# A change to a kernel

A Trainium2 kernel in Tile for eight cores. Each change is traced through the code before it is run; then its result is given, and at the end why.

## The inputs

From the reference program:

~~~python
D_MODEL = 1024
BATCH = 1
SEQ = 1024
DEPTH = 2
N_MIXERS = 4
GROUP_W = D_MODEL // N_MIXERS
CONV_K = 31
S5_CH = 16
S5_GROUPS = GROUP_W // S5_CH
S5_STATE = 64
SHORT_K = 3
DA_HEADS = 4
DA_VDIM = GROUP_W // DA_HEADS
DA_QKDIM = DA_VDIM // 2
ROT_DIM = DA_QKDIM // 4
ROPE_THETA = 500000.0
Q_BLOCK = 128
FFN_HIDDEN = -(-8 * D_MODEL // (3 * 256)) * 256
IN_CONF = 2 * GROUP_W
IN_S5 = GROUP_W
IN_SC = 3 * GROUP_W
IN_DA = 3 * GROUP_W
OFF_S5 = IN_CONF
OFF_SC = OFF_S5 + IN_S5
OFF_DA = OFF_SC + IN_SC
IN_TOTAL = OFF_DA + IN_DA
DEEPNORM_ALPHA = (2.0 * DEPTH) ** 0.25
DEEPNORM_BETA = (8.0 * DEPTH) ** -0.25
LN_EPS = 1e-5
kernel_name = "hybrid_parallel_mixer_encoder"
~~~

The reference program's inputs, by name, type and shape, before any split over the cores:

~~~text
x: bfloat16 [1, 1024, 1024]
w_in: bfloat16 [2, 1024, 2304]
w_out: bfloat16 [2, 1024, 1024]
conf_dw_w: bfloat16 [2, 31, 256]
conf_dw_b: bfloat16 [2, 256]
conf_ln_g: bfloat16 [2, 256]
conf_ln_b: bfloat16 [2, 256]
s5_a_re: bfloat16 [2, 2, 16, 64]
s5_a_im: bfloat16 [2, 2, 16, 64]
s5_log_step: bfloat16 [2, 2, 16]
s5_b_re: bfloat16 [2, 2, 16, 64, 16]
s5_b_im: bfloat16 [2, 2, 16, 64, 16]
s5_c_re: bfloat16 [2, 2, 16, 16, 64]
s5_c_im: bfloat16 [2, 2, 16, 16, 64]
s5_d: bfloat16 [2, 256]
s5_w_glu: bfloat16 [2, 256, 256]
s5_b_glu: bfloat16 [2, 256]
sc_conv_w: bfloat16 [2, 3, 256]
da_lq1: bfloat16 [2, 32]
da_lk1: bfloat16 [2, 32]
da_lq2: bfloat16 [2, 32]
da_lk2: bfloat16 [2, 32]
da_subln_g: bfloat16 [2, 64]
ln1_g: bfloat16 [2, 1024]
ln1_b: bfloat16 [2, 1024]
w_ffn1: bfloat16 [2, 1024, 2816]
w_ffn3: bfloat16 [2, 1024, 2816]
w_ffn2: bfloat16 [2, 2816, 1024]
ln2_g: bfloat16 [2, 1024]
ln2_b: bfloat16 [2, 1024]
~~~

## The kernel

This version passes the check below. Parts that the changes do not touch are left out, as marked.

~~~python
import math
from contextlib import nullcontext
import ml_dtypes
import numpy as np
import concourse.bass as bass
from concourse import mybir
from concourse.replica_groups import get_cc_xor_peer_info
A = mybir.AluOpType
F = mybir.ActivationFunctionType
X = mybir.AxisListType.X
BF = mybir.dt.bfloat16
F32 = mybir.dt.float32
DEPTH = 2
ALPHA = (2.0 * DEPTH) ** 0.25
EPS = 1e-5
GROUPS = [list(range(8))]
FCH = [(0, 512), (512, 512), (1024, 512), (1536, 512), (2048, 512), (2560, 256)]
C_ID, C_AL, C_PM, C_ON, C_EB, C_J31, C_J3, C_MK, C_END = 0, 128, 256, 384, 512, 752, 799, 830, 846
def input_shard_spec():
    return {}
def _const_table():
    t = np.zeros((128, C_END), np.float32)
# ... lines 23 to 42 left out
        pos = 8.0 * np.arange(128) + r
# ... lines 44 to 66 left out
def _body(tc, nc, ins, outs, pid, cst_d, rope_d, sb, sb2, ring, psb, pso, psa):
    class Pin:
        def __init__(self, eng):
            self.eng, self.on = eng, False
        def __getattr__(self, nm):
            f = getattr(self.eng, nm)
            def call(*a, **k):
                r = f(*a, **k)
                return tc.keep_in_program_order(r) if self.on and nm != "dma_start" else r
            return call
    V, S, G = Pin(nc.vector), Pin(nc.scalar), nc.gpsimd
    class PE:
        pin = False
        def matmul(self, *a, **k):
            r = nc.tensor.matmul(*a, **k)
            return tc.keep_in_program_order(r) if self.pin else r
        def transpose(self, *a, **k):
            r = nc.tensor.transpose(*a, **k)
            return tc.keep_in_program_order(r) if self.pin else r
    T = PE()
    def bank(shape, dt=F32):
        return psb.tile(shape, dt, name="bank", tag="bank")
    def bank_a(shape, dt=F32):
        return psa.tile(shape, dt, name="acc", tag="acc")
    def bank2(shape, dt=F32):
        return psb.tile(shape, dt, name="st", tag="st")
    wq = []
    def wdma(out, in_):
        d = nc.sync.dma_start(out=out, in_=in_)
        if len(wq) >= 2:
            tc.add_manual_dep(
                d.ins, wq[-2].ins.name,
                mybir.DependencyInfo(mybir.DependencyClass.Sync, mybir.DependencyReason.DATA),
                reason="pace",
            )
        wq.append(d)
    cst = sb.tile([128, C_END], BF, name="cst")
    S.dma_start(out=cst[:], in_=cst_d[:, :])
    xr = sb.tile([128, 1024], BF, name="xr", tag="xh")
# ... lines 106 to 109 left out
    ident = cst[:, C_ID:C_ID + 128]
# ... lines 111 to 114 left out
    def ebig(j):
        return cst[0:16, C_EB + (7 - j) * 16:C_EB + (7 - j) * 16 + 128]
    def load_wi(l):
        wi = sb.tile([128, 8, 2304], BF, name="wi", tag="wi")
        src = ins["w_in"][l].rearrange("(k p) e -> p k e", p=128)
        for c0, c1 in ((1792, 2048), (1536, 1792), (2048, 2304), (0, 256), (256, 512), (512, 768),
                       (768, 1024), (1024, 1280), (1280, 1536)):
            wdma(wi[:, :, c0:c1], src[:, :, c0:c1])
        return wi
    def load_wo(l):
        wg = sb.tile([128, 2, 256], BF, name="wg", tag="wg")
        wdma(wg[:], ins["s5_w_glu"][l].rearrange("(t p) e -> p t e", p=128))
        wo = sb.tile([128, 6, 1024], BF, name="wo", tag="wo")
        src = ins["w_out"][l, 0:768].rearrange("(t p) e -> p t e", p=128)
        for t in (0, 2, 4):
            wdma(wo[:, t:t + 2, :], src[:, t:t + 2, :])
        wod = sb.tile([64, 4, 1024], BF, name="wod", tag="wod")
        wdma(wod[:], ins["w_out"][l, 768:1024].rearrange("(h e) d -> e h d", h=4))
        return wg, wo, wod
    def load_chunk(l, f):
        o, w = FCH[f]
        w1 = ring.tile([128, 8, 512], BF, name="w1", tag="w1")
        w3 = ring.tile([128, 8, 512], BF, name="w3", tag="w3")
        w2 = ring.tile([128, 4, 1024], BF, name="w2", tag="w2")
        s1 = ins["w_ffn1"][l].rearrange("(k p) e -> p k e", p=128)
        s3 = ins["w_ffn3"][l].rearrange("(k p) e -> p k e", p=128)
        s2 = ins["w_ffn2"][l].rearrange("(j p) e -> p j e", p=128)
        for dst, src in ((w1, s1), (w3, s3)):
            for h in range(0, 8, 4):
                wdma(dst[:, h:h + 4, 0:w], src[:, h:h + 4, o:o + w])
        n = w // 128
        for h in range(0, n, 2):
            wdma(w2[:, h:h + 2, :], s2[:, o // 128 + h:o // 128 + h + 2, :])
        return w1, w3, w2
    wi0 = load_wi(0)
    rope = sb.tile([128, 256], F32, name="rope")
    S.dma_start(out=rope[:], in_=rope_d[bass.ds(pid, 1)].rearrange("o p c -> (o p) c"))
    an = sb.tile([8, 3, 128], BF, name="an")
    for i, nm in enumerate(("s5_a_re", "s5_a_im")):
        S.dma_start(out=an[:, i, 0:64], in_=ins[nm].rearrange("l d (t g) n -> g (l d t) n", t=2)[bass.ds(pid, 1)].rearrange("o a n -> (o a) n"))
    ls = sb.tile([8, 1], BF, name="ls")
    S.dma_start(out=ls[:], in_=ins["s5_log_step"].rearrange("l d (t g) -> g (l d t)", t=2)[bass.ds(pid, 1)].rearrange("o (a u) -> (o a) u", u=1))
    cn = sb.tile([16, 2, 8, 64], BF, name="cn", tag="r2")
    bn = sb.tile([64, 2, 8, 16], BF, name="bn")
# ... lines 159 to 162 left out
    cw = sb.tile([31, 2, 2, 16], BF, name="cw")
    sw = sb.tile([3, 2, 2, 16], BF, name="sw")
    for l in range(DEPTH):
        G.dma_start(out=cw[:, l], in_=ins["conf_dw_w"][l].rearrange("k (t g p) -> g k t p", t=2, g=8)[bass.ds(pid, 1)].rearrange("o k t p -> (o k) t p"))
        G.dma_start(out=sw[:, l], in_=ins["sc_conv_w"][l].rearrange("k (t g p) -> g k t p", t=2, g=8)[bass.ds(pid, 1)].rearrange("o k t p -> (o k) t p"))
    lq = sb.tile([1, 4, 64], BF, name="lq")
    for i, nm in enumerate(("da_lq1", "da_lq2", "da_lk1", "da_lk2")):
        G.dma_start(out=lq[:, i, :], in_=ins[nm].rearrange("l (o d) -> o (l d)", o=1))
    sd = sb.tile([16, 4], BF, name="sd")
    prow = sb.tile([128, 128], BF, name="prow")
    V.memset(prow[:], 0.0)
    onesf = sb.tile([128, 128], F32, name="onesf")
    V.memset(onesf[:], 1.0)
    ones1 = onesf[0:1, :]
    magic = sb.tile([128, 1], F32, name="magic")
    V.memset(magic[:], 12582912.0)
    nmagic = sb.tile([128, 1], F32, name="nmagic")
    V.memset(nmagic[:], -12582912.0)
    mhalf = sb.tile([128, 4], F32, name="mhalf")
    V.memset(mhalf[:], -0.5)
    vsrc = sb.tile([128, 8, 65], BF, name="vsrc")
    V.memset(vsrc[:], 1.0)
    qkd = sb.tile([128, 8, 192], BF, name="qkd")
    V.memset(qkd[64:128, :, :], 0.0)
    V.memset(qkd[64:65, :, 0:128], 1.0)
    Q = [sb.tile([128, 8, 64], BF, name=f"Q{c}") for c in range(2)]
    V.memset(Q[0][:], 0.0)
    V.memset(Q[1][:], 0.0)
    mt = sb.tile([128, 8, 65], BF, name="mt")
    V.memset(mt[:], 0.0)
    yc = sb.tile([128, 4, 128], BF, name="yc")
    ys = sb.tile([128, 4, 128], BF, name="ys")
    V.memset(yc[:], 0.0)
    V.memset(ys[:], 0.0)
    cio = sb.tile([128, 128], F32, name="cio")
    V.tensor_tensor_scan(cio[:], onesf[:], onesf[:], -1.0, op0=A.mult, op1=A.add)
    def load_small():
        nc.sync.dma_start(out=sd[:], in_=ins["s5_d"].rearrange("l (t g p) -> g p (l t)", t=2, g=8)[bass.ds(pid, 1)].rearrange("o p a -> (o p) a"))
        for i, nm in enumerate(("ln1_g", "ln1_b", "ln2_g", "ln2_b")):
            nc.sync.dma_start(out=prow[16 * i:16 * i + 16, :], in_=ins[nm].rearrange("l (k p) -> (l k) p", p=128))
        for i, nm in enumerate(("conf_dw_b", "conf_ln_g", "conf_ln_b", "s5_b_glu")):
            nc.sync.dma_start(out=prow[64 + 4 * i:68 + 4 * i, :], in_=ins[nm].rearrange("l (k p) -> (l k) p", p=128))
        nc.sync.dma_start(out=prow[80:82, 0:64], in_=ins["da_subln_g"][:, :])
    def transpose8(src, gcol=None, bcol=None):
# ... lines 207 to 209 left out
        dst = sb2.tile([128, 8, 128], BF, name="xT", tag="xT")
# ... lines 211 to 221 left out
    T.pin = V.on = S.on = True
    xT = transpose8(xr)
    def prep_rows(pbank):
        ptp = pbank([128, 128], BF)
        T.transpose(ptp[:], prow[:], ident)
        prt = sb.tile([128, 128], F32, name="prt")
        V.tensor_copy(prt[:], ptp[:])
        hbg = sb.tile([128, 4], F32, name="hbg")
        V.tensor_scalar(hbg[:], prt[:, 76:80], 0.5, None, op0=A.mult)
        subg = sb.tile([64, 2], F32, name="subg")
        for l in range(DEPTH):
            li = 0.8 - 0.6 * math.exp(-0.3 * l)
            V.tensor_scalar(subg[:, l:l + 1], prt[0:64, 80 + l:81 + l], 1.0 - li, None, op0=A.mult)
        return prt, hbg, subg
    def pt_(nm, shape, dt=F32):
        return sb.tile(shape, dt, name=nm, tag=nm)
    def tt(E, o, a, b, op):
        E.tensor_tensor(o, a, b, op=op)
    scratch = {}
    def new_scratch(E, *parts):
        scratch[E] = parts
    def cmul(orr, oi, ar, ai, br, bi, shape, E=None):
        E = E or V
        sz = int(np.prod(shape[1:]))
        def tv(i):
            v = scratch[E][i][:, 0:sz]
            if len(shape) == 3:
                return v.rearrange("p (a b) -> p a b", a=shape[1])
            if len(shape) == 4:
                return v.rearrange("p (a b c) -> p a b c", a=shape[1], b=shape[2])
            return v
# ... lines 253 to 258 left out
    MAGIC = 12582912.0
    def reduce_(out, k, x, tmp):
        G.tensor_scalar(k, x, 1.0 / (2 * math.pi), MAGIC, op0=A.mult, op1=A.add)
        G.tensor_scalar(k, k, MAGIC, None, op0=A.subtract)
        G.tensor_scalar(tmp, k, -6.28125, None, op0=A.mult)
        G.tensor_scalar(k, k, -0.0019353071795864769, None, op0=A.mult)
        G.tensor_tensor(out, tmp, x, op=A.add)
        G.tensor_tensor(out, out, k, op=A.add)
    class Prep:
        W = 8
        def __init__(self, pf):
            self.pf = pf
            self.ap = pt_("ap", [128, 3, 8])
            self.sc = pt_("sc", [128, 18, 8])
            self.r8 = pt_("r8", [128, 8])
        def mul(self, o, a, b):
            tt(V, o, a, b, A.mult)
        def first(self):
            mul, ap, r8 = self.mul, self.ap, self.r8
            V.tensor_copy(an[:, 0:2, 64:128], an[:, 0:2, 0:64])
            V.tensor_copy(an[:, 2, :], ls[:].broadcast_to([8, 128]))
            pa = self.pf[:, 0:24].rearrange("p (i w) -> p i w", i=3)
            for i in range(3):
                T.matmul(pa[:, i, :], lhsT=an[:, i, :], rhs=ident[0:8, 0:8], start=True, stop=True)
            V.tensor_copy(ap[:], pa)
# ... lines 284 to 302 left out
        def sines(self):
            rr, sn, sh = (self.sc[:, i, :] for i in range(4, 7))
            S.activation(sn, rr, F.Sin)
            S.activation(sh, rr, F.Sin, scale=0.5)
        def trig(self, l, pool, tag):
            d, r8 = P[l], self.r8
            ct, st = pt_("ct", [128, 4, 128]), pt_("st", [128, 4, 128])
            an_ = pool.tile([128, 4, 128], F32, name=tag, tag=tag)
            d["ct"], d["st"] = ct, st
            for a in range(4):
                if a == 2:
                    yield
                S.activation(st[:, a, :], cio[:], F.Copy, scale=r8[:, 4 * l + a:4 * l + a + 1])
            yield
            V.tensor_scalar(ct[:], st[:], 1.0 / (2 * math.pi), MAGIC, op0=A.mult, op1=A.add)
            V.tensor_scalar(ct[:], ct[:], MAGIC, None, op0=A.subtract)
            V.scalar_tensor_tensor(an_[:], ct[:], -6.28125, st[:], op0=A.mult, op1=A.add)
            V.scalar_tensor_tensor(an_[:], ct[:], -0.0019353071795864769, an_[:], op0=A.mult, op1=A.add)
            V.tensor_scalar(an_[:], an_[:], 3.1415925, -3.1415925, op0=A.min, op1=A.max)
            yield
            S.activation(st[:], an_[:], F.Sin)
            d["sin"] = S.activation(ct[:], an_[:], F.Sin, scale=0.5)
        def cosine(self, l):
            ct = P[l]["ct"]
            S.activation(ct[:], ct[:], F.Square)
            S.activation(ct[:], ct[:], F.Identity, bias=onesf[:, 0:1], scale=-2.0)
        def c_stack(self, pb):
            pcn = pb[0:64, 160:416].rearrange("p (i c) -> p i c", i=2)
            for i in range(2):
                for a in range(8):
                    T.matmul(pcn[:, i, a * 16:a * 16 + 16], lhsT=cn[:, i, a, :], rhs=ident[0:16, 0:16], start=True, stop=True)
            cc = pt_("cc", [128, 2, 8, 16])
            ccf = cc[:].rearrange("p i a q -> p i (a q)")
            S.copy(ccf[0:64], pcn)
            S.mul(ccf[64:128, 0], pcn[:, 1], -1.0)
            S.copy(ccf[64:128, 1], pcn[:, 0])
            self.cc = cc
        def b_stack(self):
            bs = pt_("bs", [128, 2, 8, 16])
            S.copy(bs[0:64], bn[:])
            S.copy(bs[64:128, 0], bn[:, 1])
            S.mul(bs[64:128, 1], bn[:, 0], -1.0)
            self.bs = bs
        def lam(self):
            le = self.le
            lam0 = pt_("lam0", [1, 2])
            for l in range(DEPTH):
                li = 0.8 - 0.6 * math.exp(-0.3 * l)
                V.scalar_tensor_tensor(lam0[:, l:l + 1], le[:, 1, 1, l:l + 1], -li, le[:, 1, 0, l:l + 1], op0=A.add, op1=A.subtract)
            self.lam0 = lam0
        def lam_row(self):
            lam0, pl = self.lam0, self.pf[:, 24:26]
            T.matmul(pl, lhsT=ones1, rhs=lam0[:], start=True, stop=True)
            nlam = pt_("nlam", [128, 2])
            V.tensor_copy(nlam[:], pl)
            for l in range(DEPTH):
                P[l]["nlam"] = nlam[:, l:l + 1]
        def abar(self):
# ... lines 361 to 376 left out
            PA = pt_("PA", [128, 2, 9, 8])
# ... lines 378 to 394 left out
        def powers(self):
            Ar, Ai = self.Ar, self.Ai
            cmul(Ar[:, 2, :], Ai[:, 2, :], Ar[:, 1, :], Ai[:, 1, :], Ar[:, 1, :], Ai[:, 1, :], [128, 8])
            for (o, s_, m, w) in ((3, 1, 2, 2), (5, 1, 4, 4)):
                shp = [128, w, 8]
                cmul(Ar[:, o:o + w, :], Ai[:, o:o + w, :], Ar[:, s_:s_ + w, :], Ai[:, s_:s_ + w, :],
                     Ar[:, m, :].unsqueeze(1).broadcast_to(shp), Ai[:, m, :].unsqueeze(1).broadcast_to(shp), shp)
        def b_bar(self):
            bs = self.bs
            bb = pt_("bb", [128, 2, 8, 16])
            shp = [128, 8, 16]
            cmul(bb[:, 0], bb[:, 1], bs[:, 0], bs[:, 1], self.fr.unsqueeze(2).broadcast_to(shp),
                 self.fi.unsqueeze(2).broadcast_to(shp), shp)
            bbb = pt_("bbb", [128, 8, 16], BF)
            S.copy(bbb[:], bb[:, 0])
            self.bb, self.bbb = bb, bbb
        def conv_a(self, l, pf):
            self.wts = []
            for (w, K, J, n0, o, nm) in ((cw, 31, C_J31, 47, 0, "MC"), (sw, 3, C_J3, 31, 94, "MS")):
                pw = pf[0:16, o:o + 2 * n0].rearrange("p (t n) -> p t n", t=2)
                for t in range(2):
                    T.matmul(pw[:, t, :], lhsT=w[:, l, t, :], rhs=cst[0:K, J:J + n0], start=True, stop=True)
                wts = pt_("wts" + nm, [16, 2, n0], BF)
                S.copy(wts[:], pw)
                self.wts.append(wts)
        def conv_b(self, l, pf):
            for (wts, nb, o, nm) in zip(self.wts, (40, 24), (0, 94), ("MC", "MS")):
                pws = pf[:, o:o + 2 * nb].rearrange("p (t n) -> p t n", t=2)
                for j in range(8):
                    T.matmul(pws, lhsT=ebig(j), rhs=wts[:, :, 7 - j:7 - j + nb], start=j == 0, stop=j == 7)
                wsb = pt_("wsb" + nm, [128, 2 * nb])
                S.copy(wsb[:], pws.rearrange("p t b -> p (t b)"))
                M = pt_(nm, [128, 2, nb, 16], BF)
                tt(G, M[:].rearrange("p t b q -> p (t b) q"), wsb[:].unsqueeze(2).broadcast_to([128, 2 * nb, 16]),
                   mask16.unsqueeze(1).broadcast_to([128, 2 * nb, 16]), A.mult)
                P[l][nm] = M
        def expand(self, l, which, dr, E):
            d = P[l]
            if which == "wt":
                if dr == 0:
                    d["wt"] = sb.tile([128, 2, 4, 8, 16], BF, name="wt", tag="wt")
# ... lines 436 to 450 left out
        def decay(self, l):
            rho = pt_("rho", [128, 4, 128])
            S.copy(rho[:], self.rho8[:, 4 * l:4 * l + 4].unsqueeze(2).broadcast_to([128, 4, 128]))
            V.memset(rho[:, :, 0:1], 0.0)
            P[l]["rho"] = rho
        def vec(self, l, Ew, Ev):
            self.cosine(l)
            self.decay(l)
            for which, E in (("wt", Ew), ("vv", Ev)):
                for dr in range(2):
                    self.expand(l, which, dr, E)
        def mat(self, l, pbank):
            d, bbb = P[l], self.bbb
            vv, wt = d["vv"], d["wt"]
            wri = pt_("wri", [128, 2, 4, 128], BF)
            for i in range(2):
                ptw = pbank([128, 4, 128], BF)
                for a in range(4):
                    T.transpose(ptw[:, a, :], wt[:, i, a].rearrange("p j q -> p (j q)"), ident)
                S.copy(wri[:, i], ptw[:])
            d["wri"] = wri
        def skip(self, l, pbank):
            d, bbb, vv = P[l], self.bbb, P[l]["vv"]
            kall = pt_("kall", [16, 2, 240], BF)
            pk = pbank([16, 2, 240])
            for t in range(2):
                vf = vv[:, 0, t].rearrange("p s q -> p (s q)")
                vb = vv[:, 0, 2 + t].rearrange("p s q -> p (s q)")
                T.matmul(pk[:, t, 0:128], lhsT=bbb[:, 4 * l + 2 + t, :], rhs=vb[:, 16:144], start=True, stop=False, skip_group_check=True)
                T.matmul(pk[:, t, 112:128], lhsT=bbb[:, 4 * l + t, :], rhs=vf[:, 0:16], start=False, stop=False, skip_group_check=True)
                T.matmul(pk[:, t, 128:240], lhsT=bbb[:, 4 * l + t, :], rhs=vf[:, 16:128], start=False, stop=True, skip_group_check=True)
            sdf = pt_("sdf", [16, 4])
            V.tensor_copy(sdf[:], sd[:])
            S.copy(kall[:], pk[:])
            for t in range(2):
                V.scalar_tensor_tensor(kall[:, t, 112:128], ident[0:16, 0:16], sdf[:, 2 * l + t:2 * l + t + 1], pk[:, t, 112:128],
                                       op0=A.mult, op1=A.add)
            self.kall = kall
        def toep(self, l, pbank):
            kall = self.kall
            pm = pbank([128, 2, 128])
            for j in range(8):
                T.matmul(pm[:], lhsT=ebig(j), rhs=kall[:, :, (7 - j) * 16:(7 - j) * 16 + 128], start=j == 0, stop=j == 7)
            mm = pt_("mm", [128, 2, 128], BF)
            S.copy(mm[:], pm[:])
            P[l]["mm"] = mm
    P = [{}, {}]
    def heat(n, after=None):
        with tc.issue_after(after.ins) if after is not None else nullcontext():
            ph = bank2([128, 512])
            for _ in range(n):
                T.matmul(ph[:], lhsT=ident, rhs=cst[:, 0:512], start=True, stop=True)
    def mm8(out, wi, c0, xT, w=128):
        for k in range(8):
            T.matmul(out, lhsT=wi[:, k, c0:c0 + w], rhs=xT[:, k, :], start=k == 0, stop=k == 7)
    def layernorm(acc):
        st6 = sb2.tile([128, 2, 6], F32, name="st6", tag="st6")
        for i in range(2):
            V.bn_stats(st6[:, i, :], acc[i][:])
        mv = sb2.tile([128, 4], F32, name="mv", tag="mv")
        V.bn_aggr(mv[:, 0:2], st6[:].rearrange("p a b -> p (a b)"))
        V.tensor_scalar(mv[:, 2:3], mv[:, 1:2], EPS, None, op0=A.add)
        G.tensor_tensor(mv[:, 3:4], mv[:, 2:3], mhalf[:, 0:1], op=A.pow)
        V.scalar_tensor_tensor(mv[:, 2:3], mv[:, 0:1], -1.0, mv[:, 3:4], op0=A.mult, op1=A.mult)
        return mv
    def normalize(acc, mv, dst):
        S.activation(dst[:, 0:512], acc[0][:], F.Identity, bias=mv[:, 2:3], scale=mv[:, 3:4])
        V.tensor_scalar(dst[:, 512:1024], acc[1][:], mv[:, 0:1], mv[:, 3:4], op0=A.subtract, op1=A.mult)
    def residual(xT_):
        acc = [psa.tile([128, 512], F32, name="acc", tag="acc") for _ in range(2)]
        for k in range(8):
            T.matmul(acc[k // 4][:, (k % 4) * 128:(k % 4) * 128 + 128], lhsT=xT_[:, k, :], rhs=alphaI,
                     start=k % 4 == 0, stop=False, skip_group_check=True)
        return acc
    class QKV:
        def __init__(self, l, wi, xT):
            self.wi, self.xT = wi, xT
            self.t1 = sb.tile([128, 4, 128], BF, name="t1", tag="sa1")
            self.t2 = sb.tile([128, 4, 128], BF, name="t2", tag="sa2")
            self.qsrc = sb.tile([64, 8, 192], BF, name="qsrc", tag="qsrc")
        def proj(self, h):
            pq = bank([128, 2, 128])
            for i in range(2):
                mm8(pq[:, i, :], self.wi, (1792, 1536)[h] + 128 * i, self.xT)
            hs = slice(2 * h, 2 * h + 2)
            shp = [128, 2, 128]
            V.tensor_tensor(self.t2[:, hs], pq[:], rope[:, 128:256].unsqueeze(1).broadcast_to(shp), op=A.mult)
            V.tensor_tensor(self.t1[:, hs], pq[:], rope[:, 0:128].unsqueeze(1).broadcast_to(shp), op=A.mult)
        def rot(self, h):
            pp = bank([128, 2, 128])
            hs = slice(2 * h, 2 * h + 2)
            T.matmul(pp[:], lhsT=perm, rhs=self.t2[:, hs], start=True, stop=False)
            T.matmul(pp[:], lhsT=ident, rhs=self.t1[:, hs], start=False, stop=True)
            q5 = self.qsrc[:].rearrange("p (t hh hf) c -> p t hh hf c", t=2, hh=2)
            for hh in range(2):
                src = pp[64 * hh:64 * hh + 64]
                if h == 0:
                    dst, src = q5[:, :, hh, :, 0:128], src.unsqueeze(2).broadcast_to([64, 2, 2, 128])
                else:
                    dst, src = q5[:, :, hh, :, 128:192], src.rearrange("p t (f c) -> p t f c", f=2)
# ... lines 551 to 554 left out
        def val(self):
            pv = bank2([128, 4, 64])
            for k in range(8):
                T.matmul(pv[:], lhsT=self.xT[:, k, :], rhs=self.wi[:, k, 2048:2304], start=k == 0, stop=k == 7)
            v4 = vsrc[:].rearrange("p (h f) c -> p h f c", f=2)
            S.copy(v4[:, :, :, 0:64], pv[:].unsqueeze(2).broadcast_to([128, 4, 2, 64]))
        def send(self):
            vd = sb.tile([128, 8, 65], BF, name="vd", tag="vd")
            with tc.collective(replica_groups=GROUPS, shared_outs=[qkd[0:64], vd[:]], sems=2) as cc:
                s1, s2 = cc.sems
                i1 = cc.remote_dma_broadcast_einops(qkd[0:64], self.qsrc[:], remote_sem=s1, rearrange="R p S c -> S p R c")
                i2 = cc.remote_dma_broadcast_einops(vd[:], vsrc[:], remote_sem=s2, rearrange="R p S c -> S p R c")
                cc.wait_inc(s1, i1, acquire=[qkd[0:64]])
                cc.wait_inc(s2, i2, acquire=[vd[:]])
            return vd
    class Z:
        def __init__(self, l, wi, xT):
            self.l, self.wi, self.xT = l, wi, xT
            self.pb = bank if l == 0 else bank2
            self.zsrc = sb.tile([128, 6, 128], BF, name="zsrc", tag="zsrc")
            self.bgt = sb.tile([128, 2, 128], BF, name="bgt", tag="bgt")
        def glu(self, i):
            if i == 0:
                self.pa = self.pb([128, 4, 128])
            for j in (2 * i, 2 * i + 1):
                mm8(self.pa[:, j, :], self.wi, j * 128, self.xT)
            if i == 1:
                tg = sb.tile([128, 2, 128], F32, name="tg", tag="sa3")
                self.tg = tg
                if self.l:
                    self.gate()
        def gate(self):
            tg = self.tg
            S.activation(tg[:], self.pa[:, 2:4, :], F.Tanh, scale=0.5)
            V.scalar_tensor_tensor(self.zsrc[:, 0:2, :], tg[:], 1.0, self.pa[:, 0:2, :], op0=A.add, op1=A.mult)
        def ub(self, i):
            if i == 0:
                self.pu = bank([128, 4, 128])
            for j in (2 * i, 2 * i + 1):
                mm8(self.pu[:, j, :], self.wi, 512 + j * 128, self.xT)
            S.copy((self.zsrc[:, 2:4, :], self.bgt[:])[i], self.pu[:, 2 * i:2 * i + 2, :])
        def cv(self, i):
            if i == 0:
                self.pc = self.pb([128, 4, 128])
                self.cgs = sb.tile([128, 2, 128], F32, name="cgs", tag="cgs")
            for j in (2 * i, 2 * i + 1):
                mm8(self.pc[:, j, :], self.wi, 1024 + j * 128, self.xT)
            if i == 0:
                self.cp = S.copy(self.cgs[:], self.pc[:, 0:2, :])
            else:
                V.tensor_tensor(self.zsrc[:, 4:6, :], self.cgs[:], self.pc[:, 2:4, :], op=A.mult)
        def send(self):
            zud = sb.tile([128, 6, 128], BF, name="zud", tag="zud")
            with tc.collective(replica_groups=GROUPS, shared_outs=[zud[:]], sems=1) as cc:
                (s3,) = cc.sems
                i3 = cc.remote_dma_broadcast_einops(zud[:], self.zsrc[:], remote_sem=s3, rearrange="R (S p) t c -> S (R p) t c",
                                                    sizes={"p": 16})
                cc.wait_inc(s3, i3, acquire=[zud[:]])
            return zud
    class Attn:
        def __init__(self, l, vd):
            self.l, self.vd = l, vd
            V.tensor_copy(Q[0][0:32], qkd[0:32, :, 128:192])
            V.tensor_copy(Q[1][32:64], qkd[32:64, :, 128:192])
            self.qf = [Q[c][:].rearrange("p r c -> p (r c)") for c in range(2)]
            self.nmx = sb.tile([128, 8, 2], F32, name="nmx", tag="nmx")
            self.pT = sb.tile([128, 2304], BF, name="pT", tag="pT")
            self.pos = {}
            self.ysrc = sb.tile([64, 8, 64], BF, name="ysrc", tag="zsrc")
        def sl(self, i):
            return i % 2, slice(i // 2 * 128, i // 2 * 128 + 128)
        def scores(self, i):
            c, qs = self.sl(i)
            for h in range(2):
                pS = psa.tile([128, 4, 128], F32, name="acc", tag="acc")
                T.matmul(pS[:], lhsT=self.qf[c][:, qs], rhs=qkd[:, 4 * h:4 * h + 4, 0:128], start=True, stop=True)
                V.tensor_reduce(self.nmx[:, i, h:h + 1], pS[:].rearrange("p a b -> p (a b)"), axis=X, op=A.max, negate=True)
            self.vl = V.tensor_tensor(mt[:, i, 64:65], self.nmx[:, i, 0:1], self.nmx[:, i, 1:2], op=A.min)
        def probs(self, i):
            c, qs = self.sl(i)
            if i % 4 == 0:
                pmo = pso.tile([128, 388], F32, name="po", tag="po")
                self.pos[i // 4] = (pmo[:, 0:260].rearrange("p (c q e) -> p c q e", c=2, q=2), pmo[:, 260:388])
            pmx = self.pos[i // 4][1]
            T.matmul(pmx[0:65, :], lhsT=mt[:, i, :], rhs=ident, start=True, stop=True)
            S.copy(self.qf[c][64:65, qs], pmx[64:65, :])
            o = (i % 2) * 1024
            pT = self.pT[:, o:o + 1024].rearrange("p (r q) -> p r q", r=8)
            for g in range(2):
                pST = bank2([128, 4, 128])
                for r in range(4):
                    T.matmul(pST[:, r, :], lhsT=qkd[:, 4 * g + r, 0:128], rhs=self.qf[c][:, qs], start=True, stop=True)
                S.activation(pT[:, 4 * g:4 * g + 4, :], pST[:], F.Exp, scale=32.0 ** -0.5)
        def values(self, i):
            c, qt = i % 2, i // 2
            o = (i % 2) * 1024
            pT = self.pT[:, o:o + 1024].rearrange("p (r q) -> p r q", r=8)
            for r in range(8):
                self.last = T.matmul(self.pos[i // 4][0][:, c, qt % 2, :], lhsT=pT[:, r, :], rhs=self.vd[:, r, :], start=r == 0, stop=r == 7)
        def epilogue(self, h):
            po, l = self.pos[h][0], self.l
            rz = sb.tile([128, 2, 2], F32, name="rz", tag=f"rz{h}")
            V.reciprocal(rz[:], po[:, :, :, 64])
            V.tensor_scalar(rz[:, 1, :], rz[:, 1, :], P[l]["nlam"], None, op0=A.mult)
            oo = sb.tile([128, 2, 2, 64], F32, name="oo", tag=f"sa{h}")
            V.tensor_tensor(oo[:], po[:, :, :, 0:64], rz[:].unsqueeze(3).broadcast_to([128, 2, 2, 64]), op=A.mult)
            V.tensor_tensor(oo[:, 0], oo[:, 0], oo[:, 1], op=A.add)
            ms = sb.tile([128, 2, 2], F32, name="ms", tag=f"ms{h}")
            V.tensor_tensor(oo[:, 1], oo[:, 0], oo[:, 0], op=A.mult)
            V.tensor_reduce(ms[:, 0, :], oo[:, 1], axis=X, op=A.add)
            V.tensor_scalar(ms[:, 0, :], ms[:, 0, :], 1.0 / 64.0, EPS, op0=A.mult, op1=A.add)
            G.tensor_tensor(ms[:, 1, :], ms[:, 0, :], mhalf[:, 0:2], op=A.pow)
            self.oo, self.ms = oo, ms
        def scale(self, h):
            on = sb.tile([128, 2, 64], BF, name="on", tag=f"on{h}")
            V.tensor_tensor(on[:], self.oo[:, 0], self.ms[:, 1, :].unsqueeze(2).broadcast_to([128, 2, 64]), op=A.mult)
            self.on = on
        def finish(self, h):
            pto = bank([64, 2, 128], BF)
            for qt in range(2):
                T.transpose(pto[:, qt, :], self.on[:, qt, :], ident)
            V.tensor_scalar(self.ysrc[:, 4 * h:4 * h + 4].rearrange("p a b -> p (a b)"), pto[:].rearrange("p a b -> p (a b)"),
                            subg[:, self.l:self.l + 1], None, op0=A.mult)
    class Chan:
        def __init__(self, l, zud):
            self.d, self.zud = P[l], zud
            self.msrc = sb.tile([128, 6, 128], BF, name="msrc", tag="qsrc")
        def s5_in(self):
            d, zud = self.d, self.zud
            pw1, pw2 = bank([128, 4, 128]), bank([128, 4, 128])
            for i, pw in enumerate((pw1, pw2)):
                for a in range(4):
                    u = zud[:, 2 + a % 2, :]
                    if a >= 2:
                        u = u[:, ::-1]
                    T.matmul(pw[:, a, :], lhsT=d["wri"][:, i, a, :], rhs=u, start=True, stop=True)
            r1 = sb.tile([128, 4, 128], F32, name="r1", tag="wt")
            r2 = sb.tile([128, 4, 128], F32, name="r2", tag="r2")
            V.tensor_tensor(r1[:], pw1[:], d["ct"][:], op=A.mult)
            S.copy(r2[:, 2:4], pw2[:, 2:4])
            for E, src, h in ((G, r2, slice(2, 4)), (V, pw2, slice(0, 2))):
                E.tensor_tensor(r2[:, h], src[:, h], d["st"][:, h], op=A.mult)
                E.tensor_tensor(r1[:, h], r1[:, h], r2[:, h], op=A.add)
            self.r1, self.r2 = r1, r2
        def s5_scan(self):
            d, r1, r2 = self.d, self.r1, self.r2
            for E, h in ((V, slice(0, 2)), (G, slice(2, 4))):
                fl = lambda t: t[:, h].rearrange("p a c -> p (a c)")
                V.tensor_tensor_scan(fl(r2), fl(d["rho"]), fl(r1), 0.0, op0=A.mult, op1=A.add)
                E.tensor_tensor(yc[:, h, 1:128], r2[:, h, 0:127], d["ct"][:, h, 0:127], op=A.mult)
                if E is G:
                    G.tensor_scalar(r2[:, h], r2[:, h], -1.0, None, op0=A.mult)
                    G.tensor_tensor(ys[:, h, 1:128], r2[:, h, 0:127], d["st"][:, h, 0:127], op=A.mult)
                else:
                    V.scalar_tensor_tensor(ys[:, h, 1:128], r2[:, h, 0:127], -1.0, d["st"][:, h, 0:127], op0=A.mult, op1=A.mult)
        def conv(self):
            d, zud, msrc = self.d, self.zud, self.msrc
            pcv = bank([128, 4, 128])
            for (o, M, nd, base) in ((0, d["MC"], 2, 0), (2, d["MS"], 1, 4)):
                for t in range(2):
                    order = [0] + [x for x in range(-nd, nd + 1) if x]
                    for ix, dl in enumerate(order):
                        lo, hi = max(0, -dl), 128 - max(0, dl)
                        s = (nd - dl) * 8
                        T.matmul(pcv[:, o + t, lo:hi], lhsT=M[:, t, s:s + 8, :].rearrange("p b q -> p (b q)"),
                                 rhs=zud[:, base + t, lo + dl:hi + dl], start=ix == 0, stop=ix == len(order) - 1,
                                 skip_group_check=True)
            S.copy(msrc[:, 0:2, :], pcv[:, 0:2, :])
            S.copy(msrc[:, 4:6, :], pcv[:, 2:4, :])
        def s5_out(self):
            d, zud, msrc = self.d, self.zud, self.msrc
            py = bank([128, 2, 128])
            for t in range(2):
                T.matmul(py[:, t, :], lhsT=d["mm"][:, t, :], rhs=zud[:, 2 + t, :], start=True, stop=False)
                for a in (t, 2 + t):
                    o = 16 if a < 2 else 0
                    for i, yy in enumerate((yc, ys)):
                        rhs = yy[:, a, :]
                        if a >= 2:
                            rhs = rhs[:, ::-1]
                        T.matmul(py[:, t, :], lhsT=d["vv"][:, i, a].rearrange("p s q -> p (s q)")[:, o:o + 128], rhs=rhs,
                                 start=False, stop=(a >= 2 and i == 1))
            y0 = sb.tile([128, 2, 128], F32, name="y0", tag="sa2")
            y1 = sb.tile([128, 2, 128], F32, name="y1", tag="sa3")
            S.activation(y0[:], py[:], F.Square)
            V.scalar_tensor_tensor(y1[:], y0[:], 1.0 / 0.044715, py[:], op0=A.add, op1=A.mult)
            S.activation(y1[:], y1[:], F.Tanh, scale=0.044715 * math.sqrt(2.0 / math.pi))
            V.scalar_tensor_tensor(msrc[:, 2:4, :], y1[:], 1.0, py[:], op0=A.add, op1=A.mult)
        def send(self):
            mdst = sb.tile([128, 6, 128], BF, name="mdst", tag="mdst")
            with tc.collective(replica_groups=GROUPS, shared_outs=[mdst[:]], sems=1) as cc:
                (s1,) = cc.sems
                i1 = cc.remote_dma_broadcast_einops(mdst[:], self.msrc[:], remote_sem=s1,
                                                    rearrange="R (S p) t c -> S (R p) t c", sizes={"p": 16})
                cc.wait_inc(s1, i1, acquire=[mdst[:]])
            return mdst
    class Own:
        def __init__(self, l, mdst, bgt, wog):
            self.l, self.mdst, self.bgt, self.wog = l, mdst, bgt, wog
        def first(self):
            l, mdst = self.l, self.mdst
            wg = self.wog[0]
            zc = sb.tile([128, 2, 128], BF, name="zc", tag="zc")
            for t in range(2):
                V.tensor_scalar(zc[:, t, :], mdst[:, t, :], prt[:, 64 + 2 * l + t:65 + 2 * l + t], None, op0=A.add)
            pmn = bank([128, 128])
            for t in range(2):
                T.matmul(pmn[:], lhsT=ones256, rhs=zc[:, t, :], start=t == 0, stop=t == 1)
            pgl = bank([128, 2, 128])
            for o in range(2):
                for t in range(2):
                    T.matmul(pgl[:, o, :], lhsT=wg[:, t, o * 128:o * 128 + 128], rhs=mdst[:, 2 + t, :], start=t == 0, stop=t == 1)
            xc = sb.tile([128, 2, 128], F32, name="xc", tag="xc")
            V.tensor_tensor(xc[:], zc[:], pmn[:].unsqueeze(1).broadcast_to([128, 2, 128]), op=A.subtract)
            sq = sb.tile([128, 2, 128], BF, name="sq", tag="sq")
            G.tensor_tensor(sq[:], xc[:], xc[:], op=A.mult)
            ycs = sb.tile([128, 2, 128], BF, name="ycs", tag="ycs")
            G.tensor_tensor(ycs[:], self.bgt[:], mdst[:, 4:6, :], op=A.mult)
            tgl = sb.tile([128, 2, 128], F32, name="tgl", tag="sa2")
            for o in range(2):
                S.activation(tgl[:, o, :], pgl[:, o, :], F.Tanh, bias=hbg[:, 2 * l + o:2 * l + o + 1], scale=0.25)
            self.xc, self.sq, self.tgl, self.ycs = xc, sq, tgl, ycs
        def second(self):
            tgl, mdst = self.tgl, self.mdst
            pvr = bank([128, 1])
            for t in range(2):
                T.matmul(pvr[:], lhsT=self.sq[:, t, :], rhs=ones256[:, 0:1], start=t == 0, stop=t == 1)
            rs = sb.tile([128, 2], F32, name="rs", tag="rs")
            V.tensor_scalar(rs[:, 0:1], pvr[:], EPS, None, op0=A.add)
            G.tensor_tensor(rs[:, 1:2], rs[:, 0:1], mhalf[:, 0:1], op=A.pow)
            dg = sb.tile([128, 128], F32, name="dg", tag="dg")
            G.tensor_scalar(dg[:], ident, rs[:, 1:2], None, op0=A.mult)
            G.tensor_scalar(tgl[:], tgl[:], 0.25, 0.25, op0=A.mult, op1=A.add)
            ybs = sb.tile([128, 2, 128], BF, name="ybs", tag="ybs")
            G.tensor_tensor(ybs[:], tgl[:], mdst[:, 2:4, :], op=A.mult)
            self.dg, self.ybs = dg, ybs
        def third(self):
            l, xc = self.l, self.xc
            prs = bank([128, 128])
            T.matmul(prs[:], lhsT=onesf[:], rhs=self.dg[:], start=True, stop=True)
            V.tensor_tensor(xc[:], xc[:], prs[:].unsqueeze(1).broadcast_to([128, 2, 128]), op=A.mult)
            ta = sb.tile([128, 2, 128], F32, name="ta", tag="sa3")
            for t in range(2):
                g_, b_ = prt[:, 68 + 2 * l + t:69 + 2 * l + t], prt[:, 72 + 2 * l + t:73 + 2 * l + t]
                V.tensor_scalar(xc[:, t, :], xc[:, t, :], g_, b_, op0=A.mult, op1=A.add)
            preload(F.Silu, S.activation(ta[:], xc[:], F.Tanh, scale=0.5))
            V.tensor_scalar(ta[:], ta[:], 0.5, 0.5, op0=A.mult, op1=A.add)
            yas = sb.tile([128, 2, 128], BF, name="yas", tag="yas")
            V.tensor_tensor(yas[:], ta[:], xc[:], op=A.mult)
            self.yas = yas
        def project(self, acc, yy, ko):
            for t in range(2):
                for h in range(2):
                    T.matmul(acc[h][:], lhsT=yy[:, t, :], rhs=self.wog[1][:, ko + t, h * 512:h * 512 + 512], start=False, stop=False,
                             skip_group_check=True)
    warm = sb.tile([1, 2], F32, name="warm")
    def preload(func, after):
        with tc.issue_after(after.ins):
            S.activation(warm[:, 1:2], onesf[0:1, 0:1], func)
    chunks = {}
    wog = wi1 = None
    for l in range(DEPTH):
        wi = wi0 if l == 0 else wi1
        T.pin = l == 0
        qk, z = QKV(l, wi, xT), Z(l, wi, xT)
        bgt = z.bgt
        if l == 0:
            pf = pso.tile([128, 512], F32, name="po", tag="po")
            pg = pso.tile([128, 512], F32, name="po", tag="po")
            cv2 = sb.tile([128, 2, 256], F32, name="cv2", tag="r2")
            new_scratch(V, cv2[:, 0], cv2[:, 1], *(sb.tile([128, 256], F32, name=t, tag=t)[:] for t in ("xc", "yas")))
            new_scratch(G, *(sb2.tile([128, 288], F32, name=t, tag=t)[:] for t in ("sa", "hT") for _ in range(2)))
            prep = Prep(pf)
            qk.proj(0)
            prep.first()
            sec = prep.second()
            next(sec)
            qk.rot(0)
            for _ in sec:
                pass
            qk.proj(1)
            trig = prep.trig(0, sb, "xh")
            next(trig)
            qk.rot(1)
            next(trig)
            prep.lam()
            ab = prep.abar()
            next(ab)
            prep.sines()
            qk.val()
            vd = qk.send()
            prep.lam_row()
            z.glu(0)
            prep.conv_a(0, pg)
            next(trig)
            z.glu(1)
            prep.b_stack()
            next(trig, None)
            at = Attn(l, vd)
# ... lines 854 to 856 left out
            at.scores(1)
            V.on = False
            at.probs(0)
            with tc.issue_after(at.vl.ins):
                next(ab)
                z.gate()
            prep.conv_b(0, pg)
            z.ub(1)
            load_small()
# ... lines 866 to 870 left out
            at.probs(1)
            at.values(0)
            with tc.issue_after(at.vl.ins):
                for _ in ab:
                    pass
                prep.powers()
            z.cv(0)
            prep.c_stack(pg)
            at.scores(3)
            at.probs(2)
            at.values(1)
            z.cv(1)
            zud = z.send()
            ch = Chan(l, zud)
            with tc.issue_after(at.vl.ins):
                prep.b_bar()
            prep.cosine(0)
            prep.expand(0, "vv", 0, G)
            at.scores(4)
            at.probs(3)
            at.values(2)
            with tc.issue_after(at.vl.ins):
                prep.expand(0, "wt", 0, V)
            prep.expand(0, "vv", 1, G)
            at.scores(5)
            at.probs(4)
            at.values(3)
            with tc.issue_after(at.vl.ins):
                prep.expand(0, "wt", 1, V)
            prep.decay(0)
            ch.conv()
            at.scores(6)
            at.epilogue(0)
            at.probs(5)
            at.values(4)
            prep.mat(0, bank)
            at.scores(7)
            at.scale(0)
            at.probs(6)
            at.values(5)
            prt, hbg, subg = prep_rows(bank)
            at.finish(0)
            ch.s5_in()
            prep.skip(0, bank)
            at.probs(7)
            at.values(6)
            prep.toep(0, bank)
            ch.s5_scan()
            at.values(7)
            V.on = S.on = False
            with tc.high_priority():
                at.epilogue(1)
                at.scale(1)
            ch.s5_out()
            mdst = ch.send()
            ow = Own(l, mdst, bgt, wog)
            ow.first()
        else:
            for h in range(2):
                qk.proj(h)
            qk.rot(0)
            qk.val()
            qk.rot(1)
            vd = qk.send()
            for f in (z.glu, z.ub, z.cv):
                for i in range(2):
                    f(i)
            preload(F.Exp, z.cp)
            zud = z.send()
            fin_t = sb.tile([128, 10, 1024], BF, name="wi", tag="wi")
            for i, nm in enumerate(("ln2_g", "ln2_b")):
                nc.sync.dma_start(out=fin_t[:, 8 + i, :], in_=ins[nm][l].partition_broadcast(128))
            at, ch = Attn(l, vd), Chan(l, zud)
            T.pin = True
            at.scores(0)
# ... lines 946 to 948 left out
            at.probs(1)
            at.values(0)
            ch.s5_in()
            at.scores(3)
            at.probs(2)
            at.values(1)
            ch.conv()
            ch.s5_scan()
            at.scores(4)
            at.probs(3)
            at.values(2)
            at.scores(5)
            at.probs(4)
            at.values(3)
            at.epilogue(0)
            at.scale(0)
            ch.s5_out()
            at.scores(6)
            at.probs(5)
            at.values(4)
            mdst = ch.send()
            at.scores(7)
            at.probs(6)
            at.values(5)
            at.finish(0)
            at.probs(7)
            at.values(6)
            ow = Own(l, mdst, bgt, wog)
            ow.first()
            at.values(7)
            with tc.high_priority():
                at.epilogue(1)
                at.scale(1)
        acc = residual(xT)
        ow.project(acc, ow.ycs, 4)
        heat(4)
        at.finish(1)
        ow.second()
        ydst = sb.tile([64, 8, 64], BF, name="ydst", tag="ydst")
# ... lines 988 to 993 left out
        heat(4)
        ow.project(acc, ow.yas, 0)
        wod = wog[2]
        ydv = ydst[:].rearrange("p (h f) c -> p h (f c)", f=2)
# ... lines 998 to 1001 left out
        T.pin = False
        heat(6, lm)
        mv = layernorm(acc)
        xh = sb.tile([128, 1024], BF, name="xh", tag="xh")
# ... lines 1006 to 1009 left out
        def up(f):
            o, w = FCH[f]
            w1, w3, _ = chunks[l, f]
            n = w // 128
            p1, p3 = bank2([128, 4, 128]), bank([128, 4, 128])
            for (pp_, ww) in ((p1, w1), (p3, w3)):
                for j in range(n):
                    for k in range(8):
                        T.matmul(pp_[:, j, :], lhsT=ww[:, k, j * 128:j * 128 + 128], rhs=xT[:, k, :], start=k == 0, stop=k == 7)
            sa = sb2.tile([128, 4, 128], BF, name="sa", tag="sa")
            silus.append(S.activation(sa[:, 0:n, :], p1[:, 0:n, :], F.Silu))
            hT = sb2.tile([128, 4, 128], BF, name="hT", tag="hT")
            hts.append(V.tensor_tensor(hT[:, 0:n, :], sa[:, 0:n, :], p3[:, 0:n, :], op=A.mult))
            return hT
        def down(f, hT):
            o, w = FCH[f]
            w2 = chunks.pop((l, f))[2]
            n = w // 128
            last = f == len(FCH) - 1
            for (h, j) in ([(h, j) for h in range(2) for j in range(n)] if last else
                           [(h, j) for j in range(n) for h in range(2)]):
                lm = T.matmul(acc[h][:], lhsT=hT[:, j, :], rhs=w2[:, j, h * 512:h * 512 + 512], start=False,
                              stop=last and j == n - 1, skip_group_check=True)
            if last and l == 0:
                heat(6, lm)
        silus, hts = [], []
        hh_ = up(0)
        acc = residual(xT)
        for f in range(len(FCH)):
            nx = up(f + 1) if f + 1 < len(FCH) else None
            down(f, hh_)
            hh_ = nx
            if f + 3 < len(FCH):
                chunks[l, f + 3] = load_chunk(l, f + 3)
            elif l == 0:
                chunks[1, f - 3] = load_chunk(1, f - 3)
            if l == 1 and f == 1:
                G.memset(fin_t[:, 0:8, :], 0.0)
            if l == 0 and f == 1:
                for c in range(2):
                    V.memset(Q[c][64:65], 0.0)
                ctmp = sb.tile([128, 4, 288], F32, name="ctmp", tag="pT")
                new_scratch(V, *(ctmp[:, i] for i in range(4)))
                with tc.issue_after(silus[-1].ins), tc.issue_after(hts[-1].ins):
                    list(prep.trig(1, sb, "xh"))
                    prep.vec(1, V, V)
            if l == 0 and f == 3:
                pf = bank([128, 512])
                prep.conv_a(1, pf)
                prep.conv_b(1, pf)
                prep.mat(1, bank)
                prep.skip(1, bank)
                prep.toep(1, bank)
        mv = layernorm(acc)
        if l == 0:
            xh = sb.tile([128, 1024], BF, name="xh", tag="xh")
            normalize(acc, mv, xh)
            xT = transpose8(xh, 32 + l * 8, 48 + l * 8)
        else:
            xf = ring.tile([128, 1024], F32, name="w1", tag="w1")
            fin = sb.tile([128, 1024], BF, name="xh", tag="xh")
            for i in range(2):
                cs_ = slice(i * 512, i * 512 + 512)
                V.scalar_tensor_tensor(xf[:, cs_], acc[i][:], mv[:, 0:1], fin_t[:, 8, cs_], op0=A.subtract, op1=A.mult)
            for i in range(2):
# ... lines 1075 to 1095 left out
~~~

## The check

Each version is built for the chip and then run in the instruction-level simulator with its race detector on. The run must end, and the outputs must be finite and agree with the reference within bounds. A version can fail by a data race, a semaphore race, a deadlock, NaN or inf, wrong values, a read of memory that it has not written, or a refusal by the build. The simulator fills memory that was never written with NaN and refuses most reads of bytes that still belong to an earlier tile. Tile gives a tile its slot at its first write; tiles of one tag take their slots in the order in which the code first writes them, while other ready work may be reordered; a deadlock over slots is found when the kernel is built.

## Change 1, to the kernel above

~~~diff
--- before.py
+++ after.py
@@ -619,7 +619,7 @@
             self.qf = [Q[c][:].rearrange("p r c -> p (r c)") for c in range(2)]
             self.nmx = sb.tile([128, 8, 2], F32, name="nmx", tag="nmx")
             self.pT = sb.tile([128, 2304], BF, name="pT", tag="pT")
-            self.pos = {}
+            self.pos, self.oo, self.ms, self.on = {}, {}, {}, {}
             self.ysrc = sb.tile([64, 8, 64], BF, name="ysrc", tag="zsrc")
         def sl(self, i):
             return i % 2, slice(i // 2 * 128, i // 2 * 128 + 128)
@@ -664,15 +664,15 @@
             V.tensor_reduce(ms[:, 0, :], oo[:, 1], axis=X, op=A.add)
             V.tensor_scalar(ms[:, 0, :], ms[:, 0, :], 1.0 / 64.0, EPS, op0=A.mult, op1=A.add)
             G.tensor_tensor(ms[:, 1, :], ms[:, 0, :], mhalf[:, 0:2], op=A.pow)
-            self.oo, self.ms = oo, ms
+            self.oo[h], self.ms[h] = oo, ms
         def scale(self, h):
             on = sb.tile([128, 2, 64], BF, name="on", tag=f"on{h}")
-            V.tensor_tensor(on[:], self.oo[:, 0], self.ms[:, 1, :].unsqueeze(2).broadcast_to([128, 2, 64]), op=A.mult)
-            self.on = on
+            V.tensor_tensor(on[:], self.oo[h][:, 0], self.ms[h][:, 1, :].unsqueeze(2).broadcast_to([128, 2, 64]), op=A.mult)
+            self.on[h] = on
         def finish(self, h):
             pto = bank([64, 2, 128], BF)
             for qt in range(2):
-                T.transpose(pto[:, qt, :], self.on[:, qt, :], ident)
+                T.transpose(pto[:, qt, :], self.on[h][:, qt, :], ident)
             V.tensor_scalar(self.ysrc[:, 4 * h:4 * h + 4].rearrange("p a b -> p (a b)"), pto[:].rearrange("p a b -> p (a b)"),
                             subg[:, self.l:self.l + 1], None, op0=A.mult)
     class Chan:
@@ -900,27 +900,27 @@
             prep.decay(0)
             ch.conv()
             at.scores(6)
-            at.epilogue(0)
             at.probs(5)
             at.values(4)
             prep.mat(0, bank)
             at.scores(7)
-            at.scale(0)
+            ch.s5_in()
             at.probs(6)
             at.values(5)
-            prt, hbg, subg = prep_rows(bank)
-            at.finish(0)
-            ch.s5_in()
-            prep.skip(0, bank)
+            ch.s5_scan()
             at.probs(7)
             at.values(6)
+            prep.skip(0, bank)
+            at.values(7)
+            at.epilogue(0)
+            prt, hbg, subg = prep_rows(bank)
             prep.toep(0, bank)
-            ch.s5_scan()
-            at.values(7)
             V.on = S.on = False
             with tc.high_priority():
                 at.epilogue(1)
-                at.scale(1)
+            at.scale(0)
+            at.scale(1)
+            at.finish(0)
             ch.s5_out()
             mdst = ch.send()
             ow = Own(l, mdst, bgt, wog)
@@ -1045,15 +1045,17 @@
                 chunks[1, f - 3] = load_chunk(1, f - 3)
             if l == 1 and f == 1:
                 G.memset(fin_t[:, 0:8, :], 0.0)
-            if l == 0 and f == 1:
+            if l == 0 and f == 0:
                 for c in range(2):
                     V.memset(Q[c][64:65], 0.0)
                 ctmp = sb.tile([128, 4, 288], F32, name="ctmp", tag="pT")
-                new_scratch(V, *(ctmp[:, i] for i in range(4)))
+                new_scratch(G, *(ctmp[:, i] for i in range(4)))
+                cv2 = sb.tile([128, 2, 256], F32, name="cv2", tag="r2")
+                new_scratch(V, cv2[:, 0], cv2[:, 1], *(sb.tile([128, 256], F32, name=t, tag=t)[:] for t in ("xc", "yas")))
                 with tc.issue_after(silus[-1].ins), tc.issue_after(hts[-1].ins):
                     list(prep.trig(1, sb, "xh"))
-                    prep.vec(1, V, V)
-            if l == 0 and f == 3:
+                    prep.vec(1, V, G)
+            if l == 0 and f == 4:
                 pf = bank([128, 512])
                 prep.conv_a(1, pf)
                 prep.conv_b(1, pf)
~~~

### Trace

1. The hunks, in order.
 - Hunk 1: `self.oo`, `self.ms` and `self.on` become dicts in `Attn.__init__`.
 - Hunk 2: `epilogue`, `scale` and `finish` store and read these by `h` (tags `sa{h}`, `ms{h}`, `on{h}`, PSUM tag `bank`).
 - Hunk 3: the layer-0 tail is reordered. `s5_in` and `s5_scan` move up; `skip` goes after `values(6)`; `epilogue(0)`, `prep_rows` and `toep` go after `values(7)`; both `scale` calls and `finish(0)` follow `epilogue(1)`, outside `high_priority`. Tags `wt`, `r2`, `bank`, `po`, `sa0`, `zsrc`.
 - Hunk 4: layer-1 preparation runs at f=0, with `vv` on G using `ctmp` (tag `pT`) and `wt` on V using a new `cv2` (tag `r2`) plus `xc` and `yas`. The matrix part moves from f=3 to f=4.

2. Dict names. Is each key written before it is read?
 - Layer 0 runs `epilogue(0)`, `epilogue(1)`, `scale(0)`, `scale(1)`, `finish(0)`, and after `residual`, `finish(1)`. `oo[0]` and `oo[1]` exist before the scales, and `on[0]`, `on[1]` before the finishes.
 - Layer 1 runs `epilogue(0)`, `scale(0)`, `finish(0)`, `epilogue(1)`, `scale(1)`, `finish(1)`. The keys are present there too.
 - With both epilogues before `scale(0)`, a single attribute would have held the h=1 tile. The dict is what keeps h=0 right.
 - Storage: `oo` for h=0 has tag `sa0` and for h=1 tag `sa1`. `sa1` also held `t1`, whose last reader is `rot(1)`, long past. Both are 1024 bytes per partition. `rz`, `ms` and `on` carry h in their tags, so holding both halves live shares no slot.

3. `subg`, `prt` and `hbg`. `finish` reads `subg`, and `prep_rows(bank)` binds it. In the new order `prep_rows` precedes `at.finish(0)`, and `Own.first`, which reads `prt` and `hbg`, comes later still. `prow` is filled by `load_small()` far earlier. `skip` reads `sd` from the same call. Every name is bound in time.

4. `s5_in` moved ahead of `probs(6)`. What does it consume?
 - `d["wri"]` is written by `prep.mat(0, bank)`, which stays before it. `d["ct"]` and `d["st"]` are finished by `trig` and `prep.cosine(0)`, also earlier. `zud` was already read by `ch.conv()`.
 - Slots: `r1` takes tag `wt`, whose holder is last read by the transposes in `mat`, earlier on T. `r2` takes tag `r2`, held by `cv2`, last used as V scratch for `expand(0, "wt", 1, V)`, also earlier.
 - Could pinned order form a cycle? T does the mat transposes, `scores(7)`, then the `pw1`/`pw2` matmuls. The `S.copy(r2[:, 2:4], ...)` waits on these and precedes the copies and Exp of `probs(6)`. Each wait points backward in the written order.

5. `s5_scan` after `values(5)`.
 - `rho` comes from `prep.decay(0)`, before `conv`. The second V scan needs `r1[:, 2:4]` from G's add, which needs the S copy of `pw2` and V's `r1` multiply. Both are earlier.
 - On G the earlier work is the `vv` expansion, which waits on nothing later. The two V scans write disjoint halves of `r2`, and each half's readers on V or G are dependencies that Tile tracks.
 - `yc` and `ys` column 0 keep the zeros from the opening memsets. Their reader `s5_out` is after. No reversal arises.

6. PSUM `bank` in the new order: mat twice, `pw1`, `pw2`, `pk`, `ptp`, `pm`, `pto`, `py`. Each is evacuated by V or S instructions written before the next-but-one allocation needs the slot. `pk` has an S copy and two V updates within `skip`; those V updates touch `kall` after the S copy, and `toep` reads afterwards. Question: does delaying `epilogue(0)` starve `po`? `pos[0]` is written first at `probs(0)` and `pos[1]` at `probs(4)`. Between them and the late epilogues no further `po` tile is allocated, and layer 1's come after. Holding `pos[0]` longer therefore blocks nobody. `pmx` and the values share their tile as before.

7. The tail. `epilogue(0)` is written after `values(7)`; `values(7)` needs only `probs(7)`. `finish(0)` puts its transposes on pinned T after `toep` and before `s5_out`. They wait on `on[0]`, made by V from `ms[0]`, which needs G's pow. G has the `vv` expansion, `s5_in` and `s5_scan` work before that, and no item there depends on a later T instruction. `high_priority` lets `epilogue(1)` move earlier, but its inputs are `pos[1]` and `nlam`, and its tiles are disjoint from those of h=0. `ysrc` (tag `zsrc`) is first written in `finish(0)`, after `z.send` read `zsrc`.

8. Hunk 4, scratch sizes. `ctmp` is 4·288·4 = 4608 bytes, and `pT` is 2304·2 = 4608, so the slot is unchanged. Layer 0 used 256-element V parts for `wt` and 288-element G parts for `vv`; now `wt` goes to V (256) and `vv` to G (288). The body of `expand` is left out, but the pairing of operand, engine and part size is the printed layer-0 one. The operands are SBUF tiles, as GpSimd requires, since the Trainium skill's PSUM page bars that engine from PSUM.

9. Hunk 4, slot holders.
 - `r2`: layer 0's `r2` is last read in `s5_scan`. `xc` and `yas`: Own's tiles end with `third` and `ow.project(acc, ow.yas, 0)`, all before the FFN. The next users are layer-1 `s5_in` and Own, after `vec`.
 - `wt`: `r1` ended in `s5_scan`. `vv`: last read in layer-0 `s5_out`. `pT`: ended with `values(7)`. `xh` in `trig`: the normalized `xh` was consumed in making `xT`; the next `xh` is written after the loop.
 - `scratch` is keyed by engine, so V and G work concurrently on separate storage.

10. Hunk 4, order. At f=0, `nx = up(1)` has already run, so `silus[-1]` and `hts[-1]` are up(1)'s. The added edges bind ACT and DVE instructions behind them, and up(1) waits on nothing in `vec`. G's `vv` work carries no such edge, but its data dependencies stand. `Q[c][64:65]` is zeroed after layer 0's last `probs` read, and layer 1's scores come later. At f=4, up(5) is already issued, so its `p3` bank is drained by `hts`, and `mat`, `skip` and `toep` then take banks in turn. `wt` and `vv` were issued at f=0, and Tile's dependencies cover the G writes. G's later `layernorm` pow is only delayed.

11. Weighing. No fault was found in names, slots, banks or waits. The riskiest new access is V's layer-1 `wt` scratch (`cv2`, `xc`, `yas`) beside G's `ctmp`. It closes on `new_scratch(V, cv2[:, 0], cv2[:, 1], ...)`, which repeats layer 0's sizes, with keys separate per engine. The remaining doubt is in the hidden `expand`, `cmul` and lines 866 to 870. The forecast is a pass.

Verdict before the run: it passes the check (chance of passing: 87 in 100).

### Result

The version passed the check.

## Why change 1 passed

A near version read memory that it had not written, or went out of bounds:

~~~text
concourse.bass_interp.WorkerFailure: Worker process crashed during simulation: 2 (exit code 1), 3 (exit code 1), 5 (exit code 1), 7 (exit code 1), 8 (exit code 1)
Worker 2 raised RuntimeError: Attempt to read data for sbuf tensor ysrc_391 (id: 63) accessed memory that's potentially conflicting with
- zsrc_201 (line 574, id: 36)
(The other workers' errors are in this exception's `raised`, and on stderr.)
~~~

From that version to this one:

~~~diff
--- before.py
+++ after.py
@@ -620,5 +620,5 @@
             self.nmx = sb.tile([128, 8, 2], F32, name="nmx", tag="nmx")
             self.pT = sb.tile([128, 2304], BF, name="pT", tag="pT")
-            self.pos = {}
+            self.pos, self.oo, self.ms, self.on = {}, {}, {}, {}
             self.ysrc = sb.tile([64, 8, 64], BF, name="ysrc", tag="zsrc")
         def sl(self, i):
@@ -665,13 +665,13 @@
             V.tensor_scalar(ms[:, 0, :], ms[:, 0, :], 1.0 / 64.0, EPS, op0=A.mult, op1=A.add)
             G.tensor_tensor(ms[:, 1, :], ms[:, 0, :], mhalf[:, 0:2], op=A.pow)
-            self.oo, self.ms = oo, ms
+            self.oo[h], self.ms[h] = oo, ms
         def scale(self, h):
             on = sb.tile([128, 2, 64], BF, name="on", tag=f"on{h}")
-            V.tensor_tensor(on[:], self.oo[:, 0], self.ms[:, 1, :].unsqueeze(2).broadcast_to([128, 2, 64]), op=A.mult)
-            self.on = on
+            V.tensor_tensor(on[:], self.oo[h][:, 0], self.ms[h][:, 1, :].unsqueeze(2).broadcast_to([128, 2, 64]), op=A.mult)
+            self.on[h] = on
         def finish(self, h):
             pto = bank([64, 2, 128], BF)
             for qt in range(2):
-                T.transpose(pto[:, qt, :], self.on[:, qt, :], ident)
+                T.transpose(pto[:, qt, :], self.on[h][:, qt, :], ident)
             V.tensor_scalar(self.ysrc[:, 4 * h:4 * h + 4].rearrange("p a b -> p (a b)"), pto[:].rearrange("p a b -> p (a b)"),
                             subg[:, self.l:self.l + 1], None, op0=A.mult)
@@ -921,4 +921,5 @@
             at.scale(0)
             at.scale(1)
+            at.finish(0)
             ch.s5_out()
             mdst = ch.send()
~~~

The easiest place to break was `ysrc`. It is a `[64, 8, 64]` bf16 tile, 1024 bytes per partition, under tag `zsrc`, so its slot last held `self.zsrc` (1536 bytes). Its only printed writer is `finish`, through `self.ysrc[:, 4 * h:4 * h + 4]`, 512 bytes per call. Full coverage therefore needs both h=0 and h=1 before the whole tile is read. The shared code after the branch supplies only `at.finish(1)`; each branch must supply `at.finish(0)` itself.

Change 1 moved that call in layer 0 from just after `prep_rows(bank)` to just after `at.scale(1)`. It still follows `subg`, which `prep_rows` binds, and precedes the use of `ysrc`.

The near version has no `at.finish(0)` in the layer-0 branch. Entries 0 to 3 of `ysrc` were then never written, and the bytes still counted as the earlier tile's. The message says so: `ysrc_391` "potentially conflicting with" `zsrc_201`. It does not name the reading instruction; likely it is the exchange into `ydst`, in left-out lines. The deciding rule is the check's, shown by the message: most reads of bytes that still belong to an earlier tile are refused, and this one was. In the kernel before the change, `at.finish(0)` stood in the branch and wrote that half.

On a chip. No chip run of this version is shown, and a pass in the simulator leaves that open.

The trace in hindsight. The forecast was right. Step 7 came closest to the deciding place: "first written in `finish(0)`, after `z.send` read `zsrc`"; step 2 listed both finishes in both layers. Neither said outright that h=0 and h=1 each fill half of `ysrc`, so the real risk is closed only by implication, and step 11 ranked the scratch tiles as riskier.

The recounts agree: 1024 bytes for `oo`, 4608 for both `ctmp` and `pT`.

Step 6's "next-but-one allocation" rests on the depth of `psb`, which is not printed. Steps 8 and 9 lean on the left-out `expand` and `cmul`. The pass settles the doubts of step 11 about these and about lines 866 to 870 for the simulator.

To carry over. When calls that each fill a slice of one tile are moved or reordered, count the calls per branch against the slices before the tile's first whole read, above all where the tile reuses another tile's tag.
